# A change to a kernel

A Trainium2 kernel in raw Bass. Each change is traced through the code before it is run; then its result is given, and at the end why.

## The inputs

From the reference program:

~~~python
D_MODEL = 1024
BATCH = 1
SEQ = 1024
DEPTH = 1
DEC_BATCH = 1
DEC_SEQ = 32
PAST_LEN = 256
CHUNK = 64
Q_BLOCK = 128
N_HEADS = 8
QK_NOPE = 64
QK_ROPE = 32
V_HEAD = 64
KV_LORA = 256
Q_LORA = 768
D_ATTN = N_HEADS * V_HEAD
D_CONV = 512
CONV_W = 3
D_MIX = D_ATTN + D_CONV
D_IN_PROJ = Q_LORA + KV_LORA + QK_ROPE + 3 * D_CONV
D_FF = ((8 * D_MODEL + 3 * 256 - 1) // (3 * 256)) * 256
ROPE_THETA = 10000.0
EPS = 1e-6
SM_SCALE = (QK_NOPE + QK_ROPE) ** -0.5
kernel_name = "hybrid_mla_shortconv_streaming_step"
_drawn_inputs = setup_inputs
def setup_inputs(seed: int = 0) -> dict:
    key = jax.random.key(seed)
    ks = jax.random.split(key, 24)
    def nrm(k, shape, s):
        return jax.random.normal(k, shape, jnp.float32) * s
    return {
        "x_prompt": nrm(ks[0], (BATCH, SEQ, D_MODEL), 1.0),
        "x_sample": nrm(ks[1], (DEC_BATCH, DEC_SEQ, D_MODEL), 1.0),
        "c_prompt": nrm(ks[2], (BATCH, D_MODEL), 1.0),
        "c_sample": nrm(ks[3], (DEC_BATCH, D_MODEL), 1.0),
        "cache_kv_latent": nrm(ks[4], (DEPTH, DEC_BATCH, PAST_LEN, KV_LORA), 1.0),
        "cache_k_rope": nrm(ks[5], (DEPTH, DEC_BATCH, PAST_LEN, QK_ROPE), 1.0),
        "state_conv": nrm(ks[6], (DEPTH, DEC_BATCH, CONV_W - 1, D_CONV), 0.5),
        "w_ada": nrm(ks[7], (DEPTH, D_MODEL, 6 * D_MODEL), 0.5 * D_MODEL ** -0.5),
        "b_ada": nrm(ks[8], (DEPTH, 6 * D_MODEL), 0.02),
        "norm_mix_g": 1.0 + nrm(ks[9], (DEPTH, D_MODEL), 0.02),
        "w_in": nrm(ks[10], (DEPTH, D_MODEL, D_IN_PROJ), D_MODEL ** -0.5),
        "q_norm_g": 1.0 + nrm(ks[11], (DEPTH, Q_LORA), 0.02),
        "w_uq": nrm(ks[12], (DEPTH, Q_LORA, N_HEADS * (QK_NOPE + QK_ROPE)), Q_LORA ** -0.5),
        "kv_norm_g": 1.0 + nrm(ks[13], (DEPTH, KV_LORA), 0.02),
        "w_ukv": nrm(ks[14], (DEPTH, KV_LORA, N_HEADS * (QK_NOPE + V_HEAD)), KV_LORA ** -0.5),
        "conv_w": nrm(ks[15], (DEPTH, CONV_W, D_CONV), CONV_W ** -0.5),
        "conv_b": nrm(ks[16], (DEPTH, D_CONV), 0.02),
        "w_out": nrm(ks[17], (DEPTH, D_MIX, D_MODEL), D_MIX ** -0.5),
        "norm_ffn_g": 1.0 + nrm(ks[18], (DEPTH, D_MODEL), 0.02),
        "w_gate": nrm(ks[19], (DEPTH, D_MODEL, D_FF), D_MODEL ** -0.5),
        "w_up": nrm(ks[20], (DEPTH, D_MODEL, D_FF), D_MODEL ** -0.5),
        "w_down": nrm(ks[21], (DEPTH, D_FF, D_MODEL), D_FF ** -0.5),
        "final_norm_g": 1.0 + nrm(ks[22], (D_MODEL,), 0.02),
    }
def setup_inputs(seed=0):
    import zlib
    import numpy as np
    out = dict(_drawn_inputs(seed))
    spreads = {}
    factors = {'cache_kv_latent': 3.052,
     'cache_k_rope': 6.111,
     'state_conv': 3.357,
     'q_norm_g': 8.0,
     'w_uq': 2.837,
     'conv_b': 8.0,
     'norm_ffn_g': 8.0,
     'final_norm_g': 2.815}
    for name, (base, spread) in spreads.items():
        noise = np.random.default_rng([zlib.crc32(name.encode()), seed]).standard_normal(out[name].shape)
        drawn = base * np.exp(spread * noise) if base else spread * noise
        out[name] = __import__('jax').numpy.asarray(drawn.astype(out[name].dtype))
    for name, factor in factors.items():
        out[name] = (out[name] * factor).astype(out[name].dtype)
    return out
~~~

## The kernel

This version passes the check below. Parts that the changes do not touch are left out, as marked.

~~~python
from contextlib import ExitStack
import numpy as np
import concourse.bass as bass
from concourse import mybir
F32 = mybir.dt.float32
F32R = mybir.dt.float32r
ALU = mybir.AluOpType
ACT = mybir.ActivationFunctionType
AX_X = mybir.AxisListType.X
P = 128
D = 1024
KD = D // P
S = 1024
SD = 32
T = S + SD
NCH = 3
CH = T // NCH
PAST = 256
TK = S + PAST + SD
HEADS = 8
NOPE, ROPE, VH = 64, 32, 64
HALF = ROPE // 2
KVR, QR = 256, 768
KQ, KKV = QR // P, KVR // P
# ... lines 25 to 30 left out
EPS = 1e-6
SCALE = float(NOPE + ROPE) ** -0.5
# ... lines 33 to 39 left out
V_BADA, V_NMIX, V_QG, V_KVG, V_CW, V_CB, V_FFN, V_FIN, V_C, V_ST, V_END = (
# ... lines 41 to 47 left out
S_AOUT = S_CQ + KQ
S_FFN = S_AOUT + 4
# ... lines 50 to 55 left out
G_CKV = G_COUT + KD
# ... lines 57 to 70 stand in the diff
def unit_of(u):
    e, t = UNIT_ORDER[u]
    if t < UNITS - 1:
        return e, P * t, P, 0, P * (t + 1), [(v, P) for v in range(t + 1)]
    return e, S, SD, S, PAST + SD, [(8, P), (9, P), (10, SD)]
def build(nc, x_prompt, x_sample, c_prompt, c_sample, cache_kv_latent, cache_k_rope, state_conv,
# ... lines 77 to 80 left out
    with ctx:
        U = T * 4
        start = nc.sbuf_base
        ctx.enter_context(nc.sbuf_tensor("arena", [P, ARENA // 4], F32))
        def at(name, shape, dt, off):
            size = 4 * int(np.prod(shape[1:]))
            assert off % 32 == 0 and off + size <= ARENA, (name, off, size)
            return nc.alloc_sbuf_tensor_at(name, shape, dt, offset=ARENA0 + off)
        ARENA0 = -(-start // 32) * 32
        X = at("X", [P, KD, T], F32, 0)
# ... lines 91 to 94 left out
        COS = at("COS", [P, T], F32, o)
        SIN = at("SIN", [P, T], F32, o + U)
        PTS = at("PTS", [P, 2, KD * P], F32, o)
        IDENT = at("IDENT", [P, P], F32, o + 2 * U)
        ONES = at("ONES", [P, P], F32, o + 2 * U + 512)
        VEC = at("VEC", [P, P], F32, o + 2 * U + 1024)
        CS = at("CS", [P, KD, 2], F32, o + 2 * U + 1536)
        MOD = at("MOD", [P, 48, 2], F32, o + 2 * U + 1600)
# ... lines 103 to 106 left out
        SUM = at("SUM", [P, 2], F32, o + 2 * U + 2176)
        RCP = at("RCP", [P, 2], F32, o + 2 * U + 2208)
# ... lines 109 to 114 stand in the diff
        YH = at("YH", [P, NJ, T], F32R, B + 16 * U)
        YL = at("YL", [P, NJ, T], F32R, B + 20 * U)
        ADA0 = at("ADA0", [P, KD, 16 * P], F32, B)
        XN = at("XN", [P, KD, T], F32, B + 16 * U)
# ... lines 119 to 122 left out
        CC = at("CC", [P, T], F32, B + 24 * U + 4256)
        BB = at("BB", [P, T], F32, B + 25 * U + 4256)
# ... lines 125 to 130 stand in the diff
        o = B + 24 * U + 5248
        SQ2 = at("SQ2", [P, T], F32, o)
        SSK = at("SSK", [P, T], F32, o + U)
# ... lines 134 to 140 stand in the diff
        KT = [at(f"KT{e}", [P, TK], F32, o + 5248 * e) for e in range(2)]
        QT = [at(f"QT{e}", [P, T], F32, o + 10496 + U * e) for e in range(2)]
        o = o + 10496 + 2 * U
        V = at("V", [P, 11, P], F32, o)
        WQP = at("WQP", [P, KQ, 2, NOPE], F32, o + 5632)
        WKP = at("WKP", [P, KKV, 2, NOPE], F32, o + 8704)
        WVP = at("WVP", [P, KKV, 2, VH], F32, o + 10752)
# ... lines 148 to 150 left out
        QF = at("QF", [P, T], F32, o)
        PL = at("PL", [P, 2, KVR], F32, o + U)
        PK = at("PK", [P, 2, ROPE], F32, o + U + 2048)
# ... lines 154 to 159 stand in the diff
        SS3 = at("SS3", [P, T], F32, B + 2 * U)
        TT3 = at("TT3", [P, 2, T], F32, B + 3 * U)
        H2H = at("H2H", [P, KD, T], F32R, B + 16 * U)
        H2L = at("H2L", [P, KD, T], F32R, B + 24 * U)
        AH = at("AH", [P, 4, T], F32R, B + 5 * U)
        AL = at("AL", [P, 4, T], F32R, B + 9 * U)
# ... lines 166 to 172 stand in the diff
            return ctx.enter_context(nc.semaphore(name))
# ... lines 174 to 179 left out
        x_turned = sem("x_turned")
        x_kept_dve = sem("x_kept_dve")
        x_kept_act = sem("x_kept_act")
        cond_ready = sem("cond_ready")
        square_summed = sem("square_summed")
# ... lines 185 to 190 stand in the diff
        ada_used = sem("ada_used")
# ... lines 192 to 196 left out
        squared = sem("squared")
        summed = sem("summed")
        dev_ready = sem("dev_ready")
        rstd_ready = sem("rstd_ready")
        h_scaled = sem("h_scaled")
        h_full = sem("h_full")
        h_hi = sem("h_hi")
        h_lo = sem("h_lo")
# ... lines 205 to 209 left out
        y_lo = sem("y_lo")
# ... lines 211 to 226 stand in the diff
        rows_turned = sem("rows_turned")
# ... lines 228 to 230 left out
        q_full = sem("q_full")
        k_full = sem("k_full")
        v_full = sem("v_full")
        q_kept = sem("q_kept")
        k_kept = sem("k_kept")
        v_kept = sem("v_kept")
        rope_loaded = sem("rope_loaded")
# ... lines 238 to 251 left out
        y_ready = sem("y_ready")
        y_turned = sem("y_turned")
        y_kept_dve = sem("y_kept_dve")
        y_kept_act = sem("y_kept_act")
        states_stored = sem("states_stored")
        x_loaded = [sem(f"x_loaded{n}") for n in range(4)]
        ada0_loaded = [sem(f"ada0_loaded{n}") for n in range(4)]
        ada_loaded = [sem(f"ada_loaded{n}") for n in range(2)]
        raw_loaded = [sem(f"raw_loaded{n}") for n in range(2)]
# ... lines 261 to 267 stand in the diff
        wout = w_out[0].rearrange("(k p) m -> p k m", p=P)
# ... lines 269 to 275 left out
        def chunks(g, rows=slice(0, P)):
            b = NCH * (g % 2)
            return PS[rows, b:b + NCH, 0:CH]
        def in_chunks(ap):
            return ap.rearrange("p (n c) -> p n c", n=NCH)
# ... lines 281 to 284 left out
        def tile_of(buf, k):
            return buf[:, k, :] if isinstance(k, int) else \
                buf[:, bass.ds(k, 1), :].rearrange("p a t -> p (a t)")
        def wait_filled(eng, g, dyn=0):
            eng.wait_ge(ps_full[g % 2], dyn + (g // 2 + 1))
        def wait_kept(eng, g, dyn=0):
            eng.wait_ge(ps_free[g % 2], dyn + (g // 2 + 2))
        def wait_loaded(eng, s, dyn=0):
            eng.wait_ge(raw_loaded[s % 2], 16 * dyn + 16 * (s // 2 + 1))
        @block.sync
        def _(sp):
# ... lines 296 to 340 left out
                load_slot(S_AOUT + n, wout[:, 0:NJ, n * 2 * P:(n + 1) * 2 * P], k=NJ)
# ... lines 342 to 368 stand in the diff
            for n in range(2, 4):
# ... lines 370 to 382 left out
            for n in range(UNITS):
# ... lines 384 to 394 stand in the diff
            pe.sem_inc(q_full, 1)
            pe.sem_inc(v_full, 1)
# ... lines 397 to 409 left out
            def ada(n, bank, col, dyn=0):
                pe.wait_ge(acc_ready, 2 * dyn + (2 * n + 6))
                for m in range(2):
                    for st in range(2):
                        mm = pe.matmul(PS[:, bank, bass.ds(col + (2 * m + st), 1)], ACC[:, st, m * P:(m + 1) * P],
                                       ONES[:, 0:1], start=True, stop=True)
                mm.then_inc(ada_used, 1)
            def begin_slot(s, dyn=0):
# ... lines 418 to 436 stand in the diff
                return [{n: w[:, n, m * P:(m + 1) * P] for n in range(k)} for w in hi_lo(s, k)]
            def total(g, ss, tiles_summed):
                pe.wait_ge(summed, tiles_summed)
                begin_group(g)
                for n in range(NCH):
# ... lines 442 to 447 stand in the diff
                for n in range(UNITS):
                    r = P if n < KD else SD
                    mm = pe.matmul(PS[:, NCH * (g % 2) + n // 4, (n % 4) * P:(n % 4) * P + r],
# ... lines 451 to 457 stand in the diff
                    pe.wait_ge(x_kept_dve, UNITS)
# ... lines 459 to 466 stand in the diff
                for n in range(6):
                    begin_slot(n, 3 * i)
# ... lines 469 to 487 left out
            with pe.Fori(0, KQ // 2) as i:
                for n in range(2):
# ... lines 490 to 496 stand in the diff
                    pe.transpose(PS[:, 6, (2 * f + n) * P:(2 * f + n + 1) * P], PL[:, n, f * P:(f + 1) * P], IDENT[:])
                for q in range(2):
# ... lines 499 to 515 stand in the diff
                for k in range(KQ):
                    for n in range(NCH):
# ... lines 518 to 525 stand in the diff
            pe.wait_ge(past_kept, 3)
            for n in range(UNITS):
                r = P if n < KD else SD
                col = n * P if n < KD else S + PAST
                if n >= 2:
                    pe.wait_ge(rows_kept, n - 1)
                for f in range(KKV):
                    pe.transpose(PS[0:r, 6 + n % 2, f * P:(f + 1) * P], LAT[:, f, col:col + r], IDENT[:])
                pe.transpose(PS[0:r, 6 + n % 2, KVR:KVR + 48], KR[0:48, col:col + r], IDENT[0:48, 0:48])\
# ... lines 535 to 540 stand in the diff
                pe.wait_ge(o_kept, PAIR_UNITS * j + 1)
                for n in range(4):
                    for k in range(KKV):
                        mm = pe.matmul(PS[:, 3 + n, 0:TK // 4], WKP[:, k].rearrange("p e d -> p (e d)"),
# ... lines 545 to 603 left out
            with pe.Fori(0, 2) as i:
                for n in range(2):
                    begin_slot(S_AOUT + n, i)
                    for m in range(2):
# ... lines 608 to 621 stand in the diff
                    begin_slot(s + n, dyn_s)
# ... lines 623 to 646 stand in the diff
                wait_loaded(act, s, dyn)
                wait_filled(act, g, dyn_g)
                act.activation(WH[:, s % 2, :], RAW[:, s % 2, :], ACT.Copy).then_inc(w_hi, 1)
# ... lines 650 to 678 left out
            for k in range(KD):
                act.wait_ge(h_scaled, k + 1)
                for st, t in ((0, slice(0, S)), (1, slice(S, T))):
# ... lines 682 to 687 stand in the diff
            def modulate(tt, hh, a, shift, n):
                for k in range(KD):
                    act.wait_ge(h_scaled, KD * n + k + 1)
# ... lines 691 to 717 left out
            for n in range(KQ):
                split_hi(S_CQ + n + 1, G_CQ + n - 1)
                keep(G_CQ + n, CQ[:, n, :])
# ... lines 721 to 727 stand in the diff
                act.activation(WQR[:, :, q], WQ[:].rearrange("p k (h c) -> p k h c", h=HEADS)[:, :, :, c:c + HALF],
                               ACT.Copy).then_inc(wq_rotary, 1)
# ... lines 730 to 736 left out
            for n in range(UNITS):
# ... lines 738 to 741 left out
                act.activation(LO[r, n % 2, :], PS[r, 6 + n % 2, 0:KVR], ACT.Copy)
                act.activation(KO[r, n % 2, :].rearrange("p (q d) -> p q d", q=2),
# ... lines 744 to 753 stand in the diff
                    if u >= 2:
                        act.wait_ge(p_turned, PAIR_UNITS * j + (u - 1))
                    src = PS[0:nq, 2 * (u % 2):2 * (u % 2) + 2, :].rearrange("p b k -> p (b k)")[:, 0:nk]
# ... lines 757 to 776 left out
            for m in range(KD):
                if m % 2 == 0:
                    split_hi(S_AOUT + m // 2 + 1, G_AOUT + m - 1)
# ... lines 780 to 791 stand in the diff
                        act.activation(in_chunks(SG[:, n // 2, :]), chunks(g + n), ACT.Silu)\
                            .then_inc(ps_free[(g + n) % 2], 1)
# ... lines 794 to 801 left out
            split_hi(S_LAST + 1, G_LAST - 1)
            for m in range(KD):
# ... lines 804 to 816 stand in the diff
            dve.sem_inc(y_full, 1)
            dve.sem_inc(y_lo, 1)
            dve.sem_inc(a_full, 2)
            dve.sem_inc(o_kept, 1)
            dve.sem_inc(exp_done, 1)
            dve.sem_inc(pt_kept, 1)
            for n in range(2):
# ... lines 824 to 829 stand in the diff
            for n in range(UNITS):
                r = P if n < KD else SD
                dve.wait_ge(x_turned, n + 1)
# ... lines 833 to 835 left out
            def add_square(ss, sq, sums, done=0):
                dve.wait_ge(squared, sums)
                dve.wait_ge(summed, done)
                dve.tensor_tensor(ss[:], ss[:], sq, ALU.add).then_inc(summed, 1)
            dve.wait_ge(square_summed, UNITS)
# ... lines 841 to 846 stand in the diff
                    .then_inc(ps_free[g % 2], 1)
            def invert(ss, n):
                dve.wait_ge(dev_ready, n + 1)
                dve.reciprocal(ss[:], ss[:]).then_inc(rstd_ready, 1)
                dve.wait_ge(rstd_ready, n + 1)
# ... lines 852 to 857 left out
            def scales(a, sc, gain):
                for st in range(2):
# ... lines 860 to 865 stand in the diff
            for k in range(KD):
                dve.tensor_tensor(XN[:, k, :], X[:, k, :], PS[:, 0:NCH, :].rearrange("p n c -> p (n c)")[:, 0:T],
# ... lines 868 to 873 stand in the diff
            dve.wait_ge(scales_ready, 2)
            def split_lo(s, dyn=0):
                dve.wait_ge(w_hi, 2 * dyn + (s + 1))
                dve.tensor_tensor(WL[:, s % 2, :], RAW[:, s % 2, :], WH[:, s % 2, :].bitcast(F32), ALU.subtract)\
                    .then_inc(w_lo, 1)
            split_lo(0)
            def normed(tt, ss, hh, hl, n):
                def rest(k):
                    dve.wait_ge(h_hi, KD * n + k + 1)
                    dve.tensor_tensor(hl[:, k, :], tt[:, k % 2, :], hh[:, k, :].bitcast(F32), ALU.subtract)\
                        .then_inc(h_lo, 1)
# ... lines 885 to 891 stand in the diff
            for k in range(KD):
# ... lines 893 to 898 left out
                dve.tensor_tensor(HL[:, k, :], XN[:, k, :], HH[:, k, :].bitcast(F32), ALU.subtract).then_inc(h_lo, 1)
            dve.wait_ge(h_lo, KD)
# ... lines 901 to 916 stand in the diff
                    split_lo(n + 1, 3 * i)
# ... lines 918 to 996 left out
            for rows, op in ((lo, ALU.subtract), (up, ALU.add)):
                for t, off in ((slice(0, S), 0), (slice(S, T), PAST)):
                    k = KR[rows, t.start + off:t.stop + off]
                    dve.tensor_tensor(k, k, TR[rows, t], op).then_inc(k_rope_step, 1)
            variance(SSK, G_NKV, KVR)
# ... lines 1002 to 1039 stand in the diff
            for e, rows in ((0, (64, 96)), (1, (0, 32))):
                for q in range(2):
# ... lines 1042 to 1047 stand in the diff
                    dve.tensor_copy(KT[e][rows, :].rearrange("p (n c) -> p n c", n=4), PS[rows, 3:7, 0:TK // 4])\
# ... lines 1049 to 1095 left out
            with dve.Fori(0, 2) as i:
                for n in range(2):
                    split_lo(S_AOUT + n + 1, i)
                    for m in range(2):
                        add_gated(G_AOUT + 2 * n + m, G1, 4 * i + (2 * n + m), 2 * i)
# ... lines 1101 to 1112 stand in the diff
                        wait_kept(dve, g + n - 1, dyn_g)
                        wait_filled(dve, g + n, dyn_g)
# ... lines 1115 to 1134 left out
            for m in range(KD):
                add_gated(G_LAST + m, G2, m)
# ... lines 1137 to 1160 stand in the diff
                    h = 2 * j + e
                    ins = pool.tensor_copy(WQP[:, :, e, :], WQ[:, :, bass.ds(h * (NOPE + ROPE), NOPE)])
# ... lines 1163 to 1201 left out
~~~

## The check

Each version is built for the chip and then run in the instruction-level simulator with its race detector on. The run must end, and the outputs must be finite and agree with the reference within bounds. A version can fail by a data race, a semaphore race, a deadlock, NaN or inf, wrong values, a read of memory that it has not written, or a refusal by the build. The simulator fills memory that was never written with NaN and refuses most reads of bytes that still belong to an earlier tile.

## Change 1, to the kernel above

~~~diff
--- before.py
+++ after.py
@@ -57,14 +57,14 @@
 G_KR = G_CKV + KKV
 G_NKV = G_KR + 1
 G_CQ = G_NKV + 1
-G_NQ = G_CQ + KQ
-G_X1 = G_NQ + 1
-G_AOUT = G_X1 + 2
+G_XA = G_CQ + KQ
+G_NQ = G_XA + 1
+G_XB = G_NQ + 1
+G_AOUT = G_XB + 1
 G_N2 = G_AOUT + KD
 G_FFN = G_N2 + 1
 G_LOOP = G_FFN + 4
 G_LAST = G_LOOP + 12 * (NG - 1)
-G_FIN = G_LAST + 8
 UNITS = 9
 PAIR_UNITS = 2 * UNITS
 UNIT_ORDER = [it for n in range(UNITS) for it in ((0, (UNITS - 1 - n) % UNITS), (1, (n - 1) % UNITS))]
@@ -109,6 +109,7 @@
         ST = at("ST", [P, NJ, 2 * (CW - 1)], F32, o + 2 * U + 2240)
         MS = at("MS", [P, UNITS + 7], F32, o + 2 * U + 2304)
         RT = at("RT", [P, UNITS + 7], F32, o + 2 * U + 2368)
+        ZERO = RT[:, UNITS + 6:UNITS + 7]
         B = o + 2 * U + 2432
         HH = at("HH", [P, KD, T], F32R, B)
         HL = at("HL", [P, KD, T], F32R, B + 8 * U)
@@ -125,6 +126,7 @@
         GG = at("GG", [P, T + 4], F32, B + 26 * U + 4256)
         ADA = at("ADA", [P, 2, KD, 2 * P], F32, B + 28 * U + 4256)
         ACC = at("ACC", [P, 2, 2 * P], F32, B + 28 * U + 4256 + 16384)
+        ACC0 = at("ACC0", [P, 2, 2, 4 * P], F32, B + 24 * U)
         CQ = at("CQ", [P, KQ, T], F32, B + 16 * U)
         CKV = at("CKV", [P, KKV, T], F32, B + 22 * U)
         KR = at("KR", [P, TK], F32, B + 24 * U)
@@ -134,7 +136,6 @@
         SSQ = at("SSQ", [P, T], F32, o + 2 * U)
         TR = at("TR", [P, T], F32, o + 3 * U)
         WQ = at("WQ", [P, KQ, QR], F32, o + 4 * U)
-        QROT = at("QROT", [P, 2, T], F32, B)
         WKV = at("WKV", [P, KKV, HEADS * (NOPE + VH)], F32, B)
         LAT = at("LAT", [P, KKV, TK], F32, B + 2 * U)
         o = B + 2 * U + 10496
@@ -154,6 +155,8 @@
         LO = at("LO", [P, 2, KVR], F32, o + U + 2304)
         KO = at("KO", [P, 2, ROPE], F32, o + U + 4352)
         WQR = at("WQR", [P, KQ, 2, HEADS, HALF], F32, o + U + 4608)
+        QROT = at("QROT", [P, 2, T], F32, B + 22 * U)
+        RSQ = at("RSQ", [P, T], F32, B + 28 * U + 1024)
         PP = at("PP", [P, 2, D], F32, B + 22 * U)
         AOL = at("AOL", [P, NJ, T], F32R, B + 24 * U)
         SQ3 = at("SQ3", [P, 2, T], F32, B)
@@ -166,7 +169,7 @@
         SG = at("SG", [P, 2, T], F32, B + 13 * U)
         SQ4 = at("SQ4", [P, 2, T], F32, B + 16 * U)
         SS4 = at("SS4", [P, T], F32, B + 18 * U)
-        ORW = at("ORW", [P, 2, D], F32, B + 19 * U)
+        ORW = at("ORW", [P, 4, D], F32, B + 19 * U)
         PS = ctx.enter_context(nc.psum_tensor("PS", [P, 8, 512], F32))
         rope_dram = nc.dram_tensor("q_rope_rows", [2, P, T], F32, kind="Internal").ap()
         def sem(name):
@@ -185,6 +188,8 @@
         tok_var = sem("tok_var")
         tok_dev = sem("tok_dev")
         tok_rstd = sem("tok_rstd")
+        totals_ready = sem("totals_ready")
+        acc0_ready = sem("acc0_ready")
         ada0_used = sem("ada0_used")
         acc_step = sem("acc_step")
         acc_ready = sem("acc_ready")
@@ -211,16 +216,17 @@
         states_kept = sem("states_kept")
         k_rope_step = sem("k_rope_step")
         lat_ready = sem("lat_ready")
-        q_ready = sem("q_ready")
         wq_loaded = sem("wq_loaded")
         wkv_loaded = sem("wkv_loaded")
         past_loaded = sem("past_loaded")
         past_turned = sem("past_turned")
         past_kept = sem("past_kept")
         zeroed = sem("zeroed")
+        wq_scaled = sem("wq_scaled")
         wq_rotary = sem("wq_rotary")
         pool_zeroed = sem("pool_zeroed")
         mask_loaded = sem("mask_loaded")
+        q_part = sem("q_part")
         q_rope_step = sem("q_rope_step")
         rope_stored = sem("rope_stored")
         k_rope_copied = sem("k_rope_copied")
@@ -261,7 +267,7 @@
         ps_full = [sem(f"ps_full{n}") for n in range(2)]
         ps_free = [sem(f"ps_free{n}") for n in range(2)]
         rows_stored = [sem(f"rows_stored{n}") for n in range(2)]
-        y_stored = [sem(f"y_stored{n}") for n in range(2)]
+        y_stored = [sem(f"y_stored{n}") for n in range(4)]
         block = ctx.enter_context(nc.Block())
         win = w_in[0].rearrange("(k p) m -> p k m", p=P)
         wada = w_ada[0].rearrange("(k p) m -> p k m", p=P)
@@ -342,27 +348,27 @@
             wait_filled(sp, G_CQ + KQ - 1)
             sp.dma_start(PL[:], cache_kv_latent[0, 0].rearrange("(n p) m -> p n m", p=P)).then_inc(past_loaded, 16)
             sp.dma_start(PK[:], cache_k_rope[0, 0].rearrange("(n p) m -> p n m", p=P)).then_inc(past_loaded, 16)
+            sp.dma_start(WKV[:], w_ukv[0].rearrange("(k p) m -> p k m", p=P)).then_inc(wkv_loaded, 16)
             sp.wait_ge(pool_zeroed, 4)
             for e, row in ((0, 80), (1, 16)):
                 sp.dma_start(QT[e][row:row + KD, :], c_qmask).then_inc(mask_loaded, 16)
                 sp.dma_start(KT[e][row:row + KD, :], c_kmask).then_inc(mask_loaded, 16)
+            sp.wait_ge(q_rope_step, 6)
+            for q in range(2):
+                sp.dma_start(rope_dram[q], QROT[:, q]).then_inc(rope_stored, 16)
+            sp.wait_ge(rope_stored, 32)
+            def load_rope(first_row):
+                for e, rows in ((0, (64, 96)), (1, (0, 32))):
+                    for q in range(2):
+                        sp.dma_start(QT[e][rows[q]:rows[q] + HALF, :],
+                                     rope_dram[q, bass.ds(first_row + HALF * e, HALF), :]).then_inc(rope_loaded, 16)
+            load_rope(0)
             for n in range(UNITS):
                 sp.wait_ge(rows_kept, n + 1)
                 r, dst, kdst = (slice(0, P), lat_p, kr_p) if n < KD else (slice(0, SD), lat_s, kr_s)
                 t = slice(n * P, (n + 1) * P) if n < KD else slice(0, SD)
                 sp.dma_start(dst[0, 0, t, :], LO[r, n % 2]).then_inc(rows_stored[n % 2], 16)
                 sp.dma_start(kdst[0, 0, t, :], KO[r, n % 2]).then_inc(rows_stored[n % 2], 16)
-            sp.wait_ge(q_rope_step, 4)
-            for q in range(2):
-                sp.dma_start(rope_dram[q], QROT[:, q]).then_inc(rope_stored, 16)
-            sp.wait_ge(rope_stored, 32)
-            sp.dma_start(WKV[:], w_ukv[0].rearrange("(k p) m -> p k m", p=P)).then_inc(wkv_loaded, 16)
-            def load_rope(first_row):
-                for e, rows in ((0, (64, 96)), (1, (0, 32))):
-                    for q in range(2):
-                        sp.dma_start(QT[e][rows[q]:rows[q] + HALF, :],
-                                     rope_dram[q, bass.ds(first_row + HALF * e, HALF), :]).then_inc(rope_loaded, 16)
-            load_rope(0)
             with sp.Fori(1, NJ) as j:
                 sp.wait_ge(s_full, PAIR_UNITS * j)
                 load_rope(2 * HALF * j)
@@ -384,11 +390,12 @@
                 sp.wait_ge(y_kept_dve, n + 1)
                 sp.wait_ge(y_kept_act, n + 1)
                 dst = y_prompt[0, n * P:(n + 1) * P, :] if n < KD else y_sample[0]
-                sp.dma_start(dst, ORW[0:P if n < KD else SD, n % 2]).then_inc(y_stored[n % 2], 16)
+                sp.dma_start(dst, ORW[0:P if n < KD else SD, n % 4]).then_inc(y_stored[n % 4], 16)
             sp.wait_ge(states_stored, 16 * 2 * NJ)
             for n in range(2):
                 sp.wait_ge(rows_stored[n], 32 * (5 - n))
-                sp.wait_ge(y_stored[n], 16 * (5 - n))
+            for n in range(4):
+                sp.wait_ge(y_stored[n], 16 * len(range(n, UNITS, 4)))
         @block.tensor
         def _(pe):
             pe.sem_inc(ada_used, 1)
@@ -418,19 +425,21 @@
                 pe.wait_ge(w_lo, 2 * dyn + (s + 3))
             def begin_group(g, dyn=0):
                 pe.wait_ge(ps_free[g % 2], dyn + (g // 2 + 1))
+            def step(g, weights, moving, k, first, last):
+                b = NCH * (g % 2)
+                for w, xs in ((weights[0][k], moving), (weights[1][k], moving[:1])):
+                    for n in range(NCH):
+                        for x in xs:
+                            mm = pe.matmul(PS[:, b + n, 0:CH], w, x[k][:, n * CH:(n + 1) * CH],
+                                           start=(first and w is weights[0][k] and x is xs[0]),
+                                           stop=(last and w is weights[1][k]))
+                if last:
+                    mm.then_inc(ps_full[g % 2], 1)
             def product(g, weights, moving, ks, before=None):
-                b = NCH * (g % 2)
                 for k in ks:
                     if before:
                         before(k)
-                    for w, xs in ((weights[0][k], moving), (weights[1][k], moving[:1])):
-                        for n in range(NCH):
-                            for x in xs:
-                                mm = pe.matmul(PS[:, b + n, 0:CH], w, x[k][:, n * CH:(n + 1) * CH],
-                                               start=(k == 0 and w is weights[0][k] and x is xs[0]),
-                                               stop=(k == ks[-1] and w is weights[1][k]))
-                mm.then_inc(ps_full[g % 2], 1)
-                return mm
+                    step(g, weights, moving, k, k == 0, k == ks[-1])
             def cut(pair, first=0):
                 return [{k: buf[:, first + k, :] for k in range(buf.shape[1] - first)} for buf in pair]
             def weights_of(s, k=KD, m=0):
@@ -442,6 +451,13 @@
                     mm = pe.matmul(PS[:, NCH * (g % 2) + n, 0:CH], ONES[:], ss[:, n * CH:(n + 1) * CH],
                                    start=True, stop=True)
                 mm.then_inc(ps_full[g % 2], 1)
+            def token_totals(bank, col, ss, tiles_summed):
+                pe.wait_ge(summed, tiles_summed)
+                for n in range(UNITS):
+                    r = P if n < KD else SD
+                    mm = pe.matmul(PS[0:r, bank, col + n:col + n + 1], ss[:, n * P:n * P + r], ONES[:, 0:1],
+                                   start=True, stop=True)
+                mm.then_inc(totals_ready, 1)
             def spread(g, norm):
                 pe.wait_ge(tok_rstd, norm)
                 begin_group(g)
@@ -451,7 +467,7 @@
                                    RT[0:r, n:n + 1].broadcast_to([r, P]), IDENT[0:r, 0:r], start=True, stop=True)
                 mm.then_inc(ps_full[g % 2], 1)
             pe.wait_ge(cond_ready, 1)
-            for m in range(16):
+            for m in (0, 1, 2, 3, 8, 9, 10, 11):
                 if m % 4 == 0:
                     pe.wait_ge(ada0_loaded[m // 4], 16)
                 if m == 2:
@@ -459,8 +475,15 @@
                     pe.wait_ge(x_kept_act, UNITS)
                     spread(G_N1, 1)
                 for k in range(KD):
-                    mm = pe.matmul(PS[:, 6, 2 * m:2 * m + 2], ADA0[:, k, m * P:(m + 1) * P], CS[:, k, :],
-                                   start=(k == 0), stop=(k == KD - 1))
+                    pe.matmul(PS[:, 6, 2 * m:2 * m + 2], ADA0[:, k, m * P:(m + 1) * P], CS[:, k, :],
+                              start=(k == 0), stop=(k == KD - 1))
+            for c in range(2):
+                pe.wait_ge(acc0_ready, 2 * c + 2)
+                for m in range(4):
+                    for st in range(2):
+                        col = 2 * (4 * (2 * c + 1) + m) + st
+                        mm = pe.matmul(PS[:, 6, col:col + 1], ACC0[:, c, st, m * P:(m + 1) * P], ONES[:, 0:1],
+                                       start=True, stop=True)
             mm.then_inc(ada0_used, 1)
             h = cut((HH, HL))
             with pe.Fori(0, 2) as i:
@@ -490,7 +513,19 @@
                     begin_slot(S_CQ + n, i)
                     begin_group(G_CQ + n, i)
                     product(G_CQ + n, weights_of(S_CQ + n), h, range(KD))
-            total(G_NQ, SSQ, 7)
+            pe.wait_ge(wq_rotary, 2)
+            for q, g in enumerate((G_XA, G_XB)):
+                begin_group(g)
+                for k in range(KQ):
+                    if q == 0 and k == KQ - 1:
+                        wait_kept(pe, G_CQ + k)
+                    for n in range(NCH):
+                        mm = pe.matmul(PS[:, NCH * (g % 2) + n, 0:CH],
+                                       WQR[:, k, q].rearrange("p h c -> p (h c)"),
+                                       CQ[:, k, n * CH:(n + 1) * CH], start=(k == 0), stop=(k == KQ - 1))
+                mm.then_inc(ps_full[g % 2], 1)
+                if q == 0:
+                    total(G_NQ, SSQ, 7)
             pe.wait_ge(past_loaded, 32)
             for n in range(2):
                 for f in range(KKV):
@@ -499,17 +534,6 @@
                     mm = pe.transpose(PS[0:HALF, 7, (2 * q + n) * P:(2 * q + n + 1) * P],
                                       PK[:, n, q * HALF:(q + 1) * HALF], IDENT[:])
             mm.then_inc(past_turned, 1)
-            pe.wait_ge(wq_rotary, 2)
-            for q in range(2):
-                begin_group(G_X1 + q)
-                for k in range(KQ):
-                    if q == 0:
-                        pe.wait_ge(q_ready, k + 1)
-                    for n in range(NCH):
-                        mm = pe.matmul(PS[:, NCH * ((G_X1 + q) % 2) + n, 0:CH],
-                                       WQR[:, k, q].rearrange("p h c -> p (h c)"),
-                                       CQ[:, k, n * CH:(n + 1) * CH], start=(k == 0), stop=(k == KQ - 1))
-                mm.then_inc(ps_full[(G_X1 + q) % 2], 1)
             def query_product(j):
                 pe.wait_ge(wqp_ready, j + 1)
                 pe.wait_ge(exp_done, PAIR_UNITS * j + 1)
@@ -518,8 +542,7 @@
                         mm = pe.matmul(PS[:, n, 0:CH], WQP[:, k].rearrange("p e d -> p (e d)"),
                                        CQ[:, k, n * CH:(n + 1) * CH], start=(k == 0), stop=(k == KQ - 1))
                 mm.then_inc(q_full, 1)
-            begin_group(G_X1 + 2)
-            begin_group(G_X1 + 3)
+            begin_group(G_NQ + 2)
             query_product(0)
             pe.wait_ge(lat_ready, 4)
             pe.wait_ge(k_rope_step, 4)
@@ -535,6 +558,7 @@
                     .then_inc(rows_turned, 1)
             pe.wait_ge(rows_kept, UNITS)
             pe.wait_ge(mask_loaded, 64)
+            begin_group(G_XB + 2)
             def pair(j, more):
                 pe.wait_ge(wkvp_ready, j + 1)
                 pe.wait_ge(pt_kept, PAIR_UNITS * j + 1)
@@ -608,14 +632,16 @@
                         g = G_AOUT + 2 * n + m
                         begin_group(g, 2 * i)
                         product(g, weights_of(S_AOUT + n, NJ, m), ao, range(NJ))
-            total(G_N2, SS3, 15)
+            token_totals(7, 0, SS3, 15)
+            spread(G_N2, 2)
             h2 = cut((H2H, H2L))
             def gate_up(s, g, dyn_s=0, dyn_g=0, first=False):
                 for n in range(4):
+                    if first and n < 2:
+                        continue
                     begin_slot(s + n, dyn_s)
                     begin_group(g + n, dyn_g)
-                    product(g + n, weights_of(s + n), h2, range(KD),
-                            before=(lambda k: pe.wait_ge(h_lo, KD + k + 1)) if first and n == 0 else None)
+                    product(g + n, weights_of(s + n), h2, range(KD))
             def down(s, g, a0, tiles_ready, dyn_s=0, dyn_g=0):
                 pe.wait_ge(a_full, tiles_ready)
                 for n in range(2):
@@ -623,24 +649,36 @@
                     for m in range(4):
                         begin_group(g + 4 * n + m, dyn_g)
                         product(g + 4 * n + m, weights_of(s + n, 2, m), cut((AH, AL), a0), range(2))
+            for n in range(2):
+                begin_slot(S_FFN + n)
+            for k in range(KD):
+                pe.wait_ge(h_lo, KD + k + 1)
+                for n in range(2):
+                    if k == 0:
+                        begin_group(G_FFN + n)
+                    step(G_FFN + n, weights_of(S_FFN + n), h2, k, k == 0, k == KD - 1)
             gate_up(S_FFN, G_FFN, first=True)
             with pe.Fori(0, (NG - 1) // 2) as i:
                 for n in range(2):
                     gate_up(S_LOOP + 6 * n, G_LOOP + 12 * n, 6 * i, 12 * i)
                     down(S_LOOP + 6 * n + 4, G_LOOP + 12 * n + 4, 2 * n, 4 * i + (2 * n + 4), 6 * i, 12 * i)
             down(S_LAST, G_LAST, 0, 2 * NG + 2)
-            total(G_FIN, SS4, 23)
             for n in range(UNITS):
                 r = P if n < KD else SD
-                if n == 0:
-                    pe.wait_ge(y_ready, KD)
-                if n >= 2:
-                    pe.wait_ge(y_kept_dve, n - 1)
-                    pe.wait_ge(y_kept_act, n - 1)
+                if n >= 3:
+                    pe.wait_ge(y_kept_dve, n - 2)
+                    pe.wait_ge(y_kept_act, n - 2)
                 for k in range(KD):
-                    mm = pe.transpose(PS[0:r, 2 * (n % 2) + k // 4, (k % 4) * P:(k % 4 + 1) * P],
+                    if n == 0:
+                        if k == 0:
+                            begin_group(G_LAST + 8)
+                            begin_group(G_LAST + 9)
+                        pe.wait_ge(y_ready, k + 1)
+                    mm = pe.transpose(PS[0:r, 2 * (n % 3) + k // 4, (k % 4) * P:(k % 4 + 1) * P],
                                       X[:, k, n * P:n * P + r], IDENT[:])
                 mm.then_inc(y_turned, 1)
+                if n == 0:
+                    token_totals(7, 0, SS4, 23)
         @block.scalar
         def _(act):
             def split_hi(s, g, dyn=0, dyn_g=0):
@@ -682,6 +720,9 @@
                     ins = act.activation(HH[:, k, t], XN[:, k, t], ACT.Identity,
                                          bias=MOD[:, SH1 + k, st:st + 1], scale=A1[:, st, k:k + 1])
                 ins.then_inc(h_hi, 1)
+            def token_root(norm):
+                act.wait_ge(tok_var, norm)
+                act.activation(MS[:, 0:UNITS], MS[:, 0:UNITS], ACT.Sqrt).then_inc(tok_dev, 1)
             def root(ss, g):
                 wait_kept(act, g)
                 act.activation(ss[:], ss[:], ACT.Sqrt).then_inc(dev_ready, 1)
@@ -721,7 +762,7 @@
                 wait_kept(act, G_CQ + n)
                 act.wait_ge(summed, n + 1)
                 act.activation(SQ2[:], CQ[:, n, :], ACT.Square).then_inc(squared, 1)
-            act.wait_ge(wq_loaded, 16)
+            act.wait_ge(wq_scaled, KQ)
             wait_filled(act, G_CQ + KQ - 1)
             for q in range(2):
                 c = NOPE + q * HALF
@@ -744,10 +785,6 @@
                                PS[r, 6 + n % 2, KVR:KVR + 64].rearrange("p (q d) -> p q d", q=2)[:, :, 0:HALF],
                                ACT.Copy).then_inc(rows_kept, 1)
             with act.Fori(0, NJ) as j:
-                act.wait_ge(q_full, j + 2)
-                for e in range(2):
-                    rows = slice(NOPE * e, NOPE * (e + 1))
-                    act.activation(in_chunks(QT[e][rows, :]), PS[rows, 0:NCH, 0:CH], ACT.Copy).then_inc(q_kept, 1)
                 def exponentials(u):
                     e, q0, nq, k0, nk, tiles = unit_of(u)
                     act.wait_ge(nm_ready, PAIR_UNITS * j + (u + 1))
@@ -780,12 +817,14 @@
                 wait_kept(act, G_AOUT + m)
                 act.wait_ge(summed, m + 7)
                 act.activation(SQ3[:, 0, :], X[:, m, :], ACT.Square).then_inc(squared, 1)
-            root(SS3, G_N2)
+            split_hi(S_FFN + 1, G_AOUT + KD - 1)
+            token_root(2)
             act.wait_ge(scales_ready, 4)
             modulate(TT3, H2H, A2, SH2, 1)
             def gate_up(s, g, tile, dyn_s=0, dyn_g=0, dyn_t=0):
                 for n in range(4):
-                    split_hi(s + n + 1, g + n - 1, dyn_s, dyn_g)
+                    if (s, n) != (S_FFN, 0):
+                        split_hi(s + n + 1, g + n - 1, dyn_s, dyn_g)
                     if n % 2 == 0:
                         act.wait_ge(a_full, dyn_t + (tile + n // 2 + 1))
                         wait_filled(act, g + n, dyn_g)
@@ -804,13 +843,18 @@
                 wait_kept(act, G_LAST + m)
                 act.wait_ge(summed, 15 + m)
                 act.activation(SQ4[:, 0, :], X[:, m, :], ACT.Square).then_inc(squared, 1)
-            root(SS4, G_FIN)
+                act.wait_ge(squared, 17 + m)
+                act.activation(X[:, m, :], X[:, m, :], ACT.Identity, bias=ZERO, scale=VEC[:, V_FIN + m:V_FIN + m + 1])\
+                    .then_inc(y_ready, 1)
+            token_root(3)
+            act.wait_ge(tok_rstd, 3)
             for n in range(UNITS):
                 r = P if n < KD else SD
                 act.wait_ge(y_turned, n + 1)
-                if n >= 2:
-                    act.wait_ge(y_stored[n % 2], 16 * (n // 2))
-                act.activation(ORW[0:r, n % 2, 512:D], PS[0:r, 2 * (n % 2) + 1, :], ACT.Copy).then_inc(y_kept_act, 1)
+                if n >= 4:
+                    act.wait_ge(y_stored[n % 4], 16 * (n // 4))
+                act.activation(ORW[0:r, n % 4, 512:D], PS[0:r, 2 * (n % 3) + 1, :], ACT.Identity, bias=ZERO[0:r],
+                               scale=RT[0:r, n:n + 1]).then_inc(y_kept_act, 1)
         @block.vector
         def _(dve):
             dve.sem_inc(w_lo, 2)
@@ -824,6 +868,7 @@
                 dve.sem_inc(ps_free[n], 1)
             dve.sem_inc(acc_ready, 4)
             dve.memset(ONES[:], 1.0)
+            dve.memset(ZERO, 0.0)
             dve.memset(MS[:], 1.0).then_inc(ones_set, 1)
             dve.wait_ge(vec_full, 1)
             dve.tensor_copy(VEC[:, 0:V_END], PS[:, 7, 0:V_END]).then_inc(vec_ready, 1)
@@ -841,6 +886,13 @@
             dve.tensor_scalar(MS[:, 0:UNITS], MS[:, 0:UNITS], 1.0 / D, EPS, ALU.mult, ALU.add).then_inc(tok_var, 1)
             dve.wait_ge(tok_dev, 1)
             dve.reciprocal(RT[:, 0:UNITS], MS[:, 0:UNITS]).then_inc(tok_rstd, 1)
+            def token_rstd(norm):
+                dve.wait_ge(totals_ready, norm - 1)
+                dve.tensor_scalar(MS[:, 0:KD], PS[:, 7, 0:KD], 1.0 / D, EPS, ALU.mult, ALU.add)
+                dve.tensor_scalar(MS[0:SD, KD:UNITS], PS[0:SD, 7, KD:UNITS], 1.0 / D, EPS, ALU.mult, ALU.add)\
+                    .then_inc(tok_var, 1)
+                dve.wait_ge(tok_dev, norm)
+                dve.reciprocal(RT[:, 0:UNITS], MS[:, 0:UNITS]).then_inc(tok_rstd, 1)
             def variance(ss, g, width):
                 wait_filled(dve, g)
                 dve.tensor_scalar(in_chunks(ss[:]), chunks(g), 1.0 / width, EPS, ALU.mult, ALU.add)\
@@ -860,6 +912,22 @@
                     dve.scalar_tensor_tensor(a[:, st, :], MOD[:, sc:sc + KD, st], 1.0, VEC[:, gain:gain + KD],
                                              ALU.add, ALU.mult).then_inc(scales_ready, 1)
             dve.wait_ge(vec_ready, 1)
+            def weighted_sum(dst, src, steps, ready):
+                for k in range(KD):
+                    for st in range(2):
+                        if k == 0:
+                            ins = dve.tensor_scalar(dst[:, st, :], src[:, k, :], CS[:, k, st:st + 1], None, ALU.mult)
+                        else:
+                            dve.wait_ge(acc_step, steps + (2 * k - 1 + st))
+                            ins = dve.scalar_tensor_tensor(dst[:, st, :], src[:, k, :], CS[:, k, st:st + 1],
+                                                           dst[:, st, :], ALU.mult, ALU.add)
+                        ins.then_inc(acc_step if k < KD - 1 else ready, 1)
+            def accumulate_first(c):
+                dve.wait_ge(ada0_loaded[2 * c + 1], 16)
+                weighted_sum(ACC0[:, c], ADA0[:, :, (2 * c + 1) * 4 * P:(2 * c + 2) * 4 * P], 14 * c, acc0_ready)
+            dve.wait_ge(cond_ready, 1)
+            dve.wait_ge(x_turned, UNITS)
+            accumulate_first(0)
             wait_filled(dve, G_N1)
             dve.wait_ge(x_kept_dve, UNITS)
             dve.wait_ge(x_kept_act, UNITS)
@@ -868,6 +936,7 @@
                                   ALU.mult).then_inc(h_scaled, 1)
             dve.wait_ge(h_scaled, KD)
             dve.sem_inc(ps_free[G_N1 % 2], 1)
+            accumulate_first(1)
             dve.wait_ge(ada0_used, 1)
             add_bias(6, 0, 16, 1)
             scales(A1, SC1, V_NMIX)
@@ -885,7 +954,7 @@
                 for k in range(KD):
                     if k >= 2:
                         dve.wait_ge(h_lo, KD * n + k - 1)
-                    dve.tensor_tensor(tt[:, k % 2, :], X[:, k, :], ss[:], ALU.mult).then_inc(h_scaled, 1)
+                    dve.tensor_tensor(tt[:, k % 2, :], X[:, k, :], ss, ALU.mult).then_inc(h_scaled, 1)
                     if k >= 1:
                         rest(k - 1)
                 rest(KD - 1)
@@ -901,16 +970,7 @@
             def accumulate(n, dyn=0):
                 dve.wait_ge(ada_loaded[n % 2], 8 * dyn + 16 * (n // 2 + 1))
                 dve.wait_ge(ada_used, dyn + (n + 1))
-                for k in range(KD):
-                    for st in range(2):
-                        w = ADA[:, n % 2, k, :]
-                        if k == 0:
-                            ins = dve.tensor_scalar(ACC[:, st, :], w, CS[:, k, st:st + 1], None, ALU.mult)
-                        else:
-                            dve.wait_ge(acc_step, 14 * dyn + (14 * n + 2 * k - 1 + st))
-                            ins = dve.scalar_tensor_tensor(ACC[:, st, :], w, CS[:, k, st:st + 1], ACC[:, st, :],
-                                                           ALU.mult, ALU.add)
-                        ins.then_inc(acc_step if k < KD - 1 else acc_ready, 1)
+                weighted_sum(ACC, ADA[:, n % 2], 14 * dyn + (14 * n + 28), acc_ready)
             dve.memset(GG[:, 0:CW - 1], 0.0).then_inc(pads_set, 1)
             with dve.Fori(0, 2) as i:
                 for n in range(6):
@@ -1002,38 +1062,42 @@
             with dve.Fori(0, KQ // 2) as i:
                 for n in range(2):
                     split_lo(S_CQ + n + 1, i)
+                    dve.wait_ge(wq_loaded, 16)
+                    dve.tensor_scalar(tile_of(WQ, 2 * i + n), tile_of(WQ, 2 * i + n),
+                                      VEC[:, bass.ds(2 * i + (V_QG + n), 1)], None, ALU.mult).then_inc(wq_scaled, 1)
                     dve.wait_ge(squared, 2 * i + (n + 3))
                     dve.wait_ge(summed, 2 * i + (n + 1))
                     dve.tensor_tensor(SSQ[:], SSQ[:], SQ2[:], ALU.add).then_inc(summed, 1)
             invert(SSK, 0)
-            variance(SSQ, G_NQ, QR)
+            wait_filled(dve, G_CQ + KQ - 1)
             for f in range(KKV):
                 for t, off in ((slice(0, S), 0), (slice(S, T), PAST)):
                     dve.scalar_tensor_tensor(LAT[:, f, t.start + off:t.stop + off], CKV[:, f, t],
                                              VEC[:, V_KVG + f:V_KVG + f + 1], SSK[:, t], ALU.mult, ALU.mult)\
                         .then_inc(lat_ready, 1)
-            invert(SSQ, 1)
-            for k in range(KQ):
-                dve.scalar_tensor_tensor(CQ[:, k, :], CQ[:, k, :], VEC[:, V_QG + k:V_QG + k + 1], SSQ[:],
-                                         ALU.mult, ALU.mult).then_inc(q_ready, 1)
-            g = G_X1
-            for q in range(2):
-                wait_filled(dve, g + q)
-            for n, (t1, t2, op) in enumerate(((COS, SIN, ALU.subtract), (SIN, COS, ALU.add))):
-                if n == 1:
-                    dve.wait_ge(q_rope_step, 3)
-                a = dve.tensor_tensor(in_chunks(QROT[:, n, :]), chunks(g), in_chunks(t1[:]), ALU.mult)
-                b = dve.tensor_tensor(in_chunks(QF[:]), chunks(g + 1), in_chunks(t2[:]), ALU.mult)
-                if n == 0:
-                    a.then_inc(q_rope_step, 1)
-                    b.then_inc(q_rope_step, 1)
-                    dve.wait_ge(q_rope_step, 2)
-                else:
-                    a.then_inc(ps_free[g % 2], 1)
-                    b.then_inc(ps_free[(g + 1) % 2], 1)
-                    wait_kept(dve, g)
-                    wait_kept(dve, g + 1)
-                dve.tensor_tensor(QROT[:, n, :], QROT[:, n, :], QF[:], op).then_inc(q_rope_step, 1)
+            dve.wait_ge(lat_ready, 4)
+            wait_filled(dve, G_XA)
+            dve.tensor_tensor(in_chunks(QROT[:, 0, :]), chunks(G_XA), in_chunks(COS[:]), ALU.mult)
+            dve.tensor_tensor(in_chunks(QROT[:, 1, :]), chunks(G_XA), in_chunks(SIN[:]), ALU.mult)\
+                .then_inc(ps_free[G_XA % 2], 1)
+            variance(SSQ, G_NQ, QR)
+            dve.wait_ge(dev_ready, 2)
+            dve.reciprocal(RSQ[:], SSQ[:]).then_inc(rstd_ready, 1)
+            dve.wait_ge(rstd_ready, 2)
+            wait_kept(dve, G_XA)
+            for buf in (QROT[:, 0, :], QROT[:, 1, :], SIN[:], COS[:]):
+                dve.tensor_tensor(buf, buf, RSQ[:], ALU.mult).then_inc(q_rope_step, 1)
+            wait_filled(dve, G_XB)
+            dve.wait_ge(q_rope_step, 4)
+            ins = dve.tensor_tensor(in_chunks(QF[:]), chunks(G_XB), in_chunks(SIN[:]), ALU.mult)
+            ins.then_inc(q_part, 1)
+            dve.wait_ge(q_part, 1)
+            dve.tensor_tensor(QROT[:, 0, :], QROT[:, 0, :], QF[:], ALU.subtract).then_inc(q_rope_step, 1)
+            dve.wait_ge(q_rope_step, 5)
+            dve.tensor_tensor(in_chunks(QF[:]), chunks(G_XB), in_chunks(COS[:]), ALU.mult)\
+                .then_inc(ps_free[G_XB % 2], 1)
+            wait_kept(dve, G_XB)
+            dve.tensor_tensor(QROT[:, 1, :], QROT[:, 1, :], QF[:], ALU.add).then_inc(q_rope_step, 1)
             dve.wait_ge(k_rope_step, 4)
             dve.wait_ge(past_kept, 3)
             dve.wait_ge(pool_zeroed, 4)
@@ -1042,6 +1106,11 @@
                     dve.tensor_copy(KT[e][rows[q]:rows[q] + HALF, :], KR[32 * q:32 * q + HALF, :])\
                         .then_inc(k_rope_copied, 1)
             with dve.Fori(0, NJ) as j:
+                dve.wait_ge(q_full, j + 2)
+                for e in range(2):
+                    rows = slice(NOPE * e, NOPE * (e + 1))
+                    dve.tensor_tensor(in_chunks(QT[e][rows, :]), PS[rows, 0:NCH, 0:CH], in_chunks(RSQ[rows, :]), ALU.mult)\
+                        .then_inc(q_kept, 1)
                 dve.wait_ge(k_full, j + 1)
                 for e in range(2):
                     rows = slice(NOPE * e, NOPE * (e + 1))
@@ -1101,12 +1170,16 @@
                         dve.wait_ge(squared, 4 * i + (2 * n + m + 9))
                         dve.wait_ge(summed, 4 * i + (2 * n + m + 7))
                         dve.tensor_tensor(SS3[:], SS3[:], SQ3[:, 0, :], ALU.add).then_inc(summed, 1)
-            variance(SS3, G_N2, D)
-            invert(SS3, 2)
-            normed(TT3, SS3, H2H, H2L, 1)
+            split_lo(S_FFN + 1)
+            token_rstd(2)
+            wait_filled(dve, G_N2)
+            normed(TT3, PS[:, 0:NCH, :].rearrange("p n c -> p (n c)")[:, 0:T] if G_N2 % 2 == 0 else
+                   PS[:, NCH:2 * NCH, :].rearrange("p n c -> p (n c)")[:, 0:T], H2H, H2L, 1)
+            dve.sem_inc(ps_free[G_N2 % 2], 1)
             def gate_up(s, g, tile, a0, dyn_s=0, dyn_g=0, dyn_t=0):
                 for n in range(4):
-                    split_lo(s + n + 1, dyn_s)
+                    if (s, n) != (S_FFN, 0):
+                        split_lo(s + n + 1, dyn_s)
                     if n % 2 == 1:
                         t = n // 2
                         count = dyn_t + (tile + t + 1)
@@ -1137,24 +1210,22 @@
                 if m >= 1:
                     add_square(SS4, SQ4[:, 0, :], 16 + m, 14 + m)
             add_square(SS4, SQ4[:, 0, :], 16 + KD, 14 + KD)
-            variance(SS4, G_FIN, D)
-            invert(SS4, 3)
-            for k in range(KD):
-                dve.scalar_tensor_tensor(X[:, k, :], X[:, k, :], VEC[:, V_FIN + k:V_FIN + k + 1], SS4[:],
-                                         ALU.mult, ALU.mult).then_inc(y_ready, 1)
+            token_rstd(3)
+            dve.wait_ge(tok_rstd, 3)
             for n in range(UNITS):
                 r = P if n < KD else SD
                 dve.wait_ge(y_turned, n + 1)
-                if n >= 2:
-                    dve.wait_ge(y_stored[n % 2], 16 * (n // 2))
-                dve.tensor_copy(ORW[0:r, n % 2, 0:512], PS[0:r, 2 * (n % 2), :]).then_inc(y_kept_dve, 1)
+                if n >= 4:
+                    dve.wait_ge(y_stored[n % 4], 16 * (n // 4))
+                dve.tensor_scalar(ORW[0:r, n % 4, 0:512], PS[0:r, 2 * (n % 3), :], RT[0:r, n:n + 1], None, ALU.mult)\
+                    .then_inc(y_kept_dve, 1)
         @block.gpsimd
         def _(pool):
             wait_filled(pool, G_CQ + KQ - 1)
             for e in range(2):
                 pool.memset(QT[e][:], 0.0).then_inc(pool_zeroed, 1)
                 pool.memset(KT[e][:], 0.0).then_inc(pool_zeroed, 1)
-            pool.wait_ge(wq_loaded, 16)
+            pool.wait_ge(wq_scaled, KQ)
             with pool.Fori(0, NJ) as j:
                 pool.wait_ge(q_full, j + 1)
                 for e in range(2):
~~~

### Trace

1. Hunks in order.
- Groups: `G_XA`, `G_NQ`, `G_XB` replace `G_NQ`, `G_X1`; `G_FIN` is dropped.
- Buffers: `ZERO` in `RT`, `ACC0` at B+24U, `QROT` moved to B+22U, `RSQ` at B+28U+1024, `ORW` with 4 slots.
- Semaphores: `totals_ready`, `acc0_ready`, `wq_scaled`, `q_part`; `q_ready` goes; `y_stored` becomes four.
- SP: `WKV` load and rope round trip move earlier; output slots become `n % 4`.
- PE: `step`, `token_totals`, half of ada0 through `ACC0`, rope products ahead of the past, interleaved first gate groups, final transposes over banks 0 to 5.
- ACT: `token_root`, early `split_hi`, `X` scaled in place, scaled output copies; the `QT` copy leaves.
- DVE: `token_rstd`, `weighted_sum`, `WQ` scaling, new rope, `QT` times `RSQ`.
- Pool: waits `wq_scaled`.

2. Do group counts still match? With c = G_CQ: XA = c+6, NQ = c+7, XB = c+8, AOUT = c+9, as before. XA is freed once (SIN product), NQ once (`variance`), XB once (COS product). AOUT needs NQ kept, AOUT+1 needs XB kept. Counts agree.

3. `query_product(0)` writes banks 0 to 2 after only `begin_group(G_NQ + 2)`. That covers NQ's banks, so NQ must be even. G_CQ has the parity of G_COUT (8+2+2 groups on). G_N1 uses banks 0:NCH, hence even; the 12 convolution groups following it suggest G_COUT odd, NQ even, XB in banks 3 to 5. The constants between are left out. `begin_group(G_XB + 2)` stands before `pair`, which writes banks 3 to 6.

4. ada0: m = 0..3 and 8..11 by matmul. `ACC0` c=0 fills columns 8..15, c=1 columns 24..31, so all 32 exist. `weighted_sum` makes 14 `acc_step` increments; k=1 waits 1+st, k=7 waits 13+st, each the previous write of that half. The second starts at 14, the loop at 28. `acc0_ready` reaches 2 then 4, as PE waits.

5. Is `ACC0`'s memory free? It covers 24U to 24U+8192, above `XN` (ending 24U) and `ADA0`. Lines 119 to 122 may put row buffers there; `dve.wait_ge(x_turned, UNITS)` and the earlier `square_summed` wait stand before the first write. `CC` overlaps later, but its contents need projection groups that PE issues after reading `ACC0`.

6. `WQ` scaling: tiles 2i+n, 0 to 5, `wq_scaled` to 6; ACT's `WQR` and Pool's `WQP` wait 6. Could `wq_loaded` inside the loop stop DVE? The SP load of `WQ` lies in left-out lines. No printed line makes it depend on this loop.

7. XA on PE: `wq_rotary` 2, then `begin_group` proves CQ tile 4 kept, and `wait_kept` at k=5 proves tile 5. ACT keeps in order, so all six are present. DVE frees XA before `variance(SSQ...)`, so XB needs no root. `invert(SSK, 0)` stands before the XA work as before; ACT's SSK root is in left-out lines. No printed cycle.

8. Rope arithmetic: QROT0 = XA·COS, QROT1 = XA·SIN, both times RSQ; SIN and COS times RSQ. Then QROT0 − XB·SIN and QROT1 + XB·COS. `q_rope_step` runs 4, 5, 6; `QF` is rewritten only after 5, by which its reader is finished. SP waits 6. The result equals the normalized query rotated, since the gain sits in `WQ`.

9. Aliases. `QROT` lies on `CKV`, last read in the LAT writes; `wait_ge(lat_ready, 4)` precedes. ACT's squares of CKV came before through `squared`. `PP` also overlaps, but exponentials require scores over rope rows loaded after `rope_stored`. `RSQ` equals `TR`'s place (24U+5248+3U = 28U+1024); TR's readers are earlier on DVE, and the `rstd_ready` wait in `invert(SSK, 0)` covers them. It ends at 29U+1024, where `WQ` begins; `AOL` ends at 28U. `WKV` and `LAT` overwrite HH after G_CQ+5 is filled.

10. `QT` now written by DVE: PE's next `query_product` waits `exp_done` for all 18 units of the preceding pair, so its score matmuls have finished reading `QT` before `q_full` rises. For j=0, `q_full` = 2 from the initial 1 plus the product. Two `q_kept` increments remain per pair. One PSUM input and one SBUF input are legal.

11. Norm 2: `token_totals` writes bank 7; DVE reads columns 0..7 fully and column 8 for 32 rows. The remaining rows of column 8 hold positive values from the memset. `tok_var` 2, `tok_dev` 2, `tok_rstd` 2 chain. `spread` gives RT[token] at flat column n·128, matching `[0:T]`. The Trainium skill's PSUM page allows one PSUM tensor input on VectorE, which `normed` respects.

12. Is the trailing `dve.sem_inc(ps_free[G_N2 % 2], 1)` early? The skill says a sequencer increment does not prove completion. The last `rest` waits `h_hi` for tile 7, which ACT raises after `h_scaled` for tile 7, so the last PSUM read is complete.

13. Does the interleaved gate deadlock? At k=0, n=1, PE waits for N2's banks, hence for all of `normed`. That needs only ACT and DVE. Slot S_FFN+1 is split early after AOUT+7 is filled, the last user of its parity; both engines skip exactly that split later. `step` starts each bank once and stops at k=7.

14. Final: the square is confirmed by `squared, 17+m` before `X` is scaled, and y_ready covers each tile. PE waits LAST+6 and LAST+7 kept before banks 0 to 5. n=3 reuses banks 0 and 1 after kept ≥ 1. SS4 totals wait 23; bank 7 was read before `tok_rstd` 2. `ORW` takes 16384 B, to below 23U, over H2H, which PE has finished. Slot reuse n=4 waits 16, n=8 waits 32; final counts are 3, 2, 2, 2. `ZERO` is column 15, untouched by reciprocals over 0:9.

15. Nothing printed fails. The riskiest access is `query_product(0)` into banks 0 to 2 beside XB, closed by `begin_group(G_NQ + 2)` given NQ even; next is `ACC0`, closed by the `x_turned` wait and the earlier `square_summed` wait. Remaining doubt lies in the left-out SP order and ACT root order. The forecast is a pass.

Verdict before the run: it passes the check (chance of passing: 77 in 100).

### Result

The version passed the check.

## Why change 1 passed

A near version deadlocked:

~~~text
DeadlockException: Deadlock detected!
simulate(): machine quiescent with 18 timeline(s) still parked — deadlock:
  core 0 I-3092: parked on SemWait { wait: SyncWait { sync_type: semaphore, id: 113, ant_name: Some("tok_rstd"), wait_mode: sem_ge_imm, wait_value: Some(2), wait_reg: None }, receive_overhead_ns: 12 }
  core 0 I-462: parked on SemWait { wait: SyncWait { sync_type: semaphore, id: 123, ant_name: Some("w_lo"), wait_mode: sem_ge_imm, wait_value: Some(33), wait_reg: None }, receive_overhead_ns: 0 }
[cut]
~~~

From that version to this one:

~~~diff
--- before.py
+++ after.py
@@ -818,6 +818,6 @@
                 act.wait_ge(summed, m + 7)
                 act.activation(SQ3[:, 0, :], X[:, m, :], ACT.Square).then_inc(squared, 1)
+            split_hi(S_FFN + 1, G_AOUT + KD - 1)
             token_root(2)
-            split_hi(S_FFN + 1, G_AOUT + KD - 1)
             act.wait_ge(scales_ready, 4)
             modulate(TT3, H2H, A2, SH2, 1)
~~~

It holds because ACT and DVE take the early split and the norm in the same order. DVE issues `split_lo(S_FFN + 1)`, then `token_rstd(2)`. The split waits for `w_hi`, which ACT raises in `split_hi(S_FFN + 1, G_AOUT + KD - 1)`. `token_rstd(2)` then raises `tok_var`, for which ACT's `token_root(2)` waits. With `split_hi` first, ACT needs only the loaded slot and the filled group, so both engines proceed.

The near version put `token_root(2)` first. ACT then waits for the second `tok_var`. DVE cannot give it, being stopped in `split_lo` on a `w_hi` that ACT would raise only after `token_root(2)`. The two wait on each other for ever.

The message shows the effect: I-3092, parked on `tok_rstd` at 2, is likely PE's `spread(G_N2, 2)`, since DVE's `reciprocal` never runs. I-462, parked on `w_lo` at 33, is likely another engine waiting for the missing low half; its line is not printed. The entries for ACT and DVE themselves are probably in the cut part. The rule comes from the code: each engine stops at an unmet wait. A run of that order on a chip is not run, but the cycle lies in the program's own waits.

The trace in hindsight. The forecast was right. 

Step 13 came nearest the deciding place: it saw that S_FFN+1 "is split early" and that both engines skip it later. It did not set `split_hi` against `token_root(2)` on ACT, nor `split_lo` against `token_rstd(2)` on DVE, which is the order that averts the cycle. Step 15 ranked `query_product(0)` and `ACC0` as riskiest instead.

Step 3 guessed the parity of `G_COUT` ("suggest G_COUT odd"). Step 5 did not see the buffers in lines 119 to 122; steps 6 and 7 did not see SP's `WQ` load and ACT's SSK root. The pass leaves no failure of those in the simulator.

To carry over. When a change moves a split that two engines hand over by semaphores past a norm that they also hand over, write out each engine's order side by side and check that neither waits for something the other issues later.
